# A change to a kernel

A Trainium2 kernel in raw Bass. Each change is traced through the code before it is run; then its result is given, and at the end why.

## The inputs

From the reference program:

~~~python
D_MODEL = 1024
BATCH = 1
SEQ = 256
DEPTH = 2
POOL_WINDOWS = (2, 4, 8, 16)
POOL_GROUP = 128
POOL_WIDTH = POOL_GROUP * len(POOL_WINDOWS)
ATTN_HEADS = 8
HEAD_DIM = 64
ATTN_WIDTH = ATTN_HEADS * HEAD_DIM
MOBA_BLOCK = 256
MOBA_TOPK = 3
Q_CHUNK = 64
RNN_BLOCKS = 10
RNN_BLOCK = 128
RNN_WIDTH = RNN_BLOCKS * RNN_BLOCK
RNN_CONV = 4
RG_C = 8.0
D_FF = 2816
FFN_CONV = 3
EPS = 1e-6
NEG_INF = -1e30
N_EVEN = (DEPTH + 1) // 2
N_ODD = DEPTH // 2
N_MIXERS = 2
N_SSD_LAYERS = (DEPTH + N_MIXERS - 1) // N_MIXERS
N_MLA_LAYERS = DEPTH // N_MIXERS
N_SUBLAYERS = 3
FFN_RES_WEIGHT = 0.5
NORM_EPS = 1e-6
SSD_EXPAND = 2
D_INNER = SSD_EXPAND * D_MODEL
SSD_HEAD_DIM = 64
SSD_HEADS = D_INNER // SSD_HEAD_DIM
SSD_GROUPS = 8
SSD_HEADS_PER_GROUP = SSD_HEADS // SSD_GROUPS
SSD_STATE = 128
SSD_CONV = 5
SSD_CHUNK = 128
SSD_CONV_CH = D_INNER + 2 * SSD_GROUPS * SSD_STATE
SSD_IN = D_INNER + SSD_CONV_CH + 2 * SSD_HEADS
SSD_NORM_GROUP = D_INNER // SSD_GROUPS
MLA_HEADS = 16
def setup_inputs(seed=0):
    out = dict(first_inputs(seed))
    for name, value in second_inputs(seed + 1).items():
        if name != "x":
            out[name + "_2"] = value
    return out
def setup_inputs(seed=0):
    import zlib
    import numpy as np
    out = dict(_drawn_inputs(seed))
    spreads = {}
    factors = {'pa_q_gain': 4.872,
     'pa_k_gain': 5.288,
     'rg_conv_b': 2.82,
     'rg_b_a': 8.0,
     'rg_b_x': 8.0,
     'ffn_conv_b': 4.939,
     'ssd_conv_b_2': 7.462,
     'ssd_d_2': 8.0,
     'ssd_norm_g_2': 3.054,
     'mla_q_norm_g_2': 8.0,
     'mla_kv_norm_g_2': 7.453,
     'mla_q_head_g_2': 8.0,
     'mla_k_head_g_2': 8.0}
    for name, (base, spread) in spreads.items():
        noise = np.random.default_rng([zlib.crc32(name.encode()), seed]).standard_normal(out[name].shape)
        drawn = base * np.exp(spread * noise) if base else spread * noise
        out[name] = jnp.asarray(drawn.astype(out[name].dtype))
    for name, factor in factors.items():
        out[name] = (out[name] * factor).astype(out[name].dtype)
    return out
~~~

## The kernel

This version passes the check below. Parts that the changes do not touch are left out, as marked.

~~~python
from contextlib import ExitStack
import numpy as np
import concourse.bass as bass
from concourse import mybir
F32 = mybir.dt.float32
F32R = mybir.dt.float32r
I32 = mybir.dt.int32
BF16 = mybir.dt.bfloat16
ALU = mybir.AluOpType
ACT = mybir.ActivationFunctionType
AX = mybir.AxisListType
P = 128
T = 256
# ... lines 14 to 21 left out
RNN = 10
HEADS1, HD1 = 8, 64
SSD_H, SSD_G = 32, 8
MLA_H = 16
EPS = 1e-6
DMA_SCRATCH = 8192
MASKED = -(2.0 ** 100)
STAGES = [("pa_in", 8), ("pa_out", 4), ("f0_up", 22), ("f0_down", 11),
# ... lines 30 to 34 left out
N0, _n = {}, 0
for _name, _s in STAGES:
    N0[_name] = _n
    _n += _s
NSLABS = _n
SLABS = dict(STAGES)
# ... lines 41 to 60 left out
for _name, _s in [("nmix0", 8), ("nmix1", 8), ("nffn0", 8), ("nffn1", 8), ("pool_scale", 4),
# ... lines 62 to 66 left out
                  ("snorm", 16), ("mqn", 3), ("mkn", 2), ("mqh", 1), ("mkh", 1), ("inv_freq", 1)]:
# ... lines 68 to 71 left out
for _name, _s in [("ident", 128), ("ones", 128), ("pair64", 128), ("rows96", 128),
# ... lines 73 to 84 left out
class Steps:
# ... lines 86 to 91 left out
    def wait(self, n):
        self.eng.wait_ge(self.sem, n if self.off is None else self.off + n)
    def link(self, ins):
        self.wait(self.put(ins))
# ... lines 96 to 100 left out
def plus(a, i, k):
    return a if i is None else i * k + a
def build(nc, x, slabs, par, con, tab, small, cvec, pos, wmod, out):
    with ExitStack() as ctx:
# ... lines 105 to 120 left out
        A1 = sb("A1", [P, 16, T])
        A2 = sb("A2", [P, 16, T])
        S = sb("S", [P, 4096])
        PAR = sb("PAR", [P, NPAR])
# ... lines 125 to 129 left out
        MOD = sb("MOD", [P, 2 * 72])
# ... lines 131 to 134 left out
        tiny = sb("tiny", [P, 256])
# ... lines 136 to 138 left out
        cols = sb("cols", [P, 4, 64])
# ... lines 140 to 146 left out
        EX = over("EX", [P, 2, 6, P], F32, hh_at + 16 * T * 4)
# ... lines 148 to 150 left out
        SW = A2[:, 0:12, :].rearrange("p a (b c) -> p (a b) c", c=P)
        INV = A2[:, 12:16, :]
        DIST = A1[:, 8:10, :].rearrange("p a t -> p (a t)")
        VT1 = A1[:, 10:14, :].rearrange("p (k a) t -> p k (a t)", k=2)
        VT2 = A2[:, 0:8, :].rearrange("p (k a) t -> p k (a t)", k=2)
        KPS, KR = A2[:, 8, :], A2[:, 9, :]
# ... lines 157 to 160 left out
        bank = [ctx.enter_context(nc.psum_tensor(f"bank{b}", [P, 512], F32)) for b in range(8)]
        names = """par_loaded late_loaded hi_ready lo_ready slab_used even_evacuated odd_evacuated
            x_ready h_ready pair_summed resid_ready squares_ready squares_folded sum_ready norm_ready
            diag_ready spread_ready scaled_ready xh_ready lin_ready gelu_ready first_queries vec_steps act_steps pool_steps
            identr_ready cond_ready cond_loaded mod_summed mod_taken mod_ready zero_ready
            angle_ready table_ready decay_z decay_u decay_l c4_ready
            qk_squares qk_sum qk_var qk_norm v_kept v_turned vt_ready pooled pool_mixed pool_kept
            cat_hi scores_ready shift_ready exp_ready prob_ready turn_ready turned_ready
            head_ready head_kept
# ... lines 170 to 176 stand in the diff
        q = {name: sem(name) for name in names}
        raw_loaded = [sem(f"raw_loaded{k}") for k in range(RAW)]
        mod_loaded = [sem(f"mod_loaded{k}") for k in range(2)]
        evacuated = (q["even_evacuated"], q["odd_evacuated"])
        block = ctx.enter_context(nc.Block())
        def col(name, k=0, i=None, step=0):
            at = COL[name] + k
            return PAR[:, at:at + 1] if i is None else PAR[:, bass.ds(i * step + at, 1)]
# ... lines 185 to 188 left out
        ident, ones = con_mat("ident"), con_mat("ones")
# ... lines 190 to 192 left out
        def _(sp):
# ... lines 194 to 196 left out
            def load(k, n, i=None):
                sp.wait_ge(q["lo_ready"], plus(2 * (n - RAW + 1), i, 2 * RAW))
                src = slabs[n] if i is None else slabs[i * RAW + n]
# ... lines 200 to 213 left out
        def _(pe):
            mm = nc.tensor.matmul
            def three(dst, n, j, xh, xl, start):
                k = n % SPLIT
                wh, wl = hi[:, k, j * P:(j + 1) * P], lo[:, k, j * P:(j + 1) * P]
                mm(dst, wh, xh, start=start, stop=False, skip_group_check=True)
                mm(dst, wh, xl, start=False, stop=False, skip_group_check=True)
                return mm(dst, wl, xh, start=False, stop=False, skip_group_check=True)
            def up_slab(stage, s, i=None):
                n = N0[stage] + s
                if s >= 4 or i is not None:
# ... lines 225 to 232 left out
            def first_up_slab(stage, preps):
                n = N0[stage]
# ... lines 235 to 241 left out
            def up_stage(stage, preps, between=None):
                loops = SLABS[stage] // 4 - 1 if SLABS[stage] >= 16 and between is None else 0
                first_up_slab(stage, preps)
                for s in range(1, 4 if loops else SLABS[stage]):
                    up_slab(stage, s)
                    if between is not None:
                        between(s)
                if loops:
# ... lines 250 to 252 left out
                    for s in range(4 + 4 * loops, SLABS[stage]):
                        up_slab(stage, s)
            def down_slab(stage, s, i=None):
                n = N0[stage] + s
                pe.wait_ge(q["h_ready"], plus(HID[stage] + s + 1, i, 4))
                for kk in range(2):
                    pe.wait_ge(q["lo_ready"], plus(2 * n + kk + 1, i, 8))
                    for m in range(KD):
                        if i is None:
                            xh, xl = HH[:, 2 * s + kk, :], HL[:, 2 * s + kk, :]
                        else:
                            xh = HH[:, bass.ds(i * 8 + 2 * s + kk, 1), :].rearrange("p a t -> p (a t)")
                            xl = HL[:, bass.ds(i * 8 + 2 * s + kk, 1), :].rearrange("p a t -> p (a t)")
# ... lines 266 to 272 stand in the diff
                       skip_group_check=True)
                loops = SLABS[stage] // 4 if SLABS[stage] > 8 else 0
                if loops:
                    with pe.Fori(0, loops) as i:
# ... lines 277 to 282 stand in the diff
                pe.wait_ge(q["h_ready"], HID[stage] + s + 1)
                pe.wait_ge(q["lo_ready"], 2 * n + 2)
                for m in range(KD):
                    for kk in range(2):
                        last = three(bank[4 + m // 2][:, m % 2 * T:(m % 2 + 1) * T], n, kk * KD + m,
                                     HH[:, 2 * s + kk, :], HL[:, 2 * s + kk, :], start=False)
                    if m % 2 and m < KD - 1:
                        last.then_inc(q["pair_summed"], 1)
                last.then_inc(q["slab_used"], 1)
            norms = [0]
            def norm(bank_of_sums=3):
# ... lines 294 to 297 left out
                for m in (0, 1, 6, 7):
                    if m >= 6:
                        pe.wait_ge(q["squares_ready"], 8 * k + m + 1)
                    for j in range(2):
                        last = mm(sums[:, j:j + 1], S[:, m * T + j * P:m * T + (j + 1) * P], ones[:, 0:1],
                                  start=(m == 0 and j == 0), stop=False, skip_group_check=True)
                last.then_inc(q["sum_ready"], 1)
                pe.wait_ge(q["diag_ready"], k + 1)
                mm(bank[4][:, 0:T], ones, R[:, 0:T], start=True, stop=True).then_inc(q["spread_ready"], 1)
            def attention(done, heads, query, key, value, pairs):
                def scores(h):
                    if h >= 2:
                        pe.wait_ge(q["exp_ready"], done + h - 1)
                    for j in range(2):
                        last = mm(bank[h % 2][:, j * T:(j + 1) * T], query(h, j), key(h),
                                  start=(j == 0), stop=(j == 1), skip_group_check=True)
                    last.then_inc(q["scores_ready"], 1)
                def turn(h):
# ... lines 316 to 318 left out
                    for k in range(2):
                        for j in range(2):
                            at = (h % 2) * 512 + j * T + k * P
                            last = nc.tensor.transpose(bank[2 + h % 2][:, k * T + j * P:k * T + (j + 1) * P],
                                                       S[:, at:at + P], ident)
                    last.then_inc(q["turn_ready"], 1)
                def output(h):
                    pe.wait_ge(q["turned_ready"], done + h + 1)
                    pair, row = h // 2, h % 2 * 64
                    if row == 0 and pair >= 2:
                        pe.wait_ge(q["head_kept"], pairs + pair - 1)
                    for k in range(2):
                        at = 1024 + (h % 2) * 512 + k * T
                        last = mm(bank[4 + pair % 2][row:row + 64, 0:T], value(h, k),
                                  S[:, at:at + T], start=(k == 0), stop=(k == 1), skip_group_check=True)
# ... lines 334 to 345 left out
            def qk_sum(s):
                pe.wait_ge(q["qk_squares"], s - 1)
                mm(bank[2 + s][:, :], con_mat("pair64"), S[:, (s - 2) * 512:(s - 1) * 512],
# ... lines 349 to 352 left out
            for j in range(2):
                for v in range(4):
                    last = nc.tensor.transpose(bank[2 + j][:, v * P:(v + 1) * P],
                                               VRAW[:, v, j * P:(j + 1) * P], ident)
            last.then_inc(q["v_turned"], 1)
            pe.wait_ge(q["vt_ready"], 1)
            attention(0, HEADS1,
                      lambda h, j: A1[h % 2 * 64:h % 2 * 64 + 64, h // 2, j * P:(j + 1) * P],
                      lambda h: A1[h % 2 * 64:h % 2 * 64 + 64, 4 + h // 2, :],
# ... lines 362 to 364 left out
            for g in range(4):
                last = mm(bank[6 + g // 2][:, g % 2 * T:(g % 2 + 1) * T], SW[:, g, :],
                          UP[:, 0, g, PAD:PAD + T], start=(g % 2 == 0), stop=(g % 2 == 1),
                          skip_group_check=True)
# ... lines 369 to 372 left out
            down_stage("f0_down")
            norm()
            def gates(s):
# ... lines 376 to 379 left out
                mm(bank[4 + s % 2][:, 0:T], SW[:, 4 + s, :], S[:, at:at + T], start=True, stop=False,
                   skip_group_check=True)
                mm(bank[4 + s % 2][:, T:2 * T], SW[:, 14 + s, :], S[:, at:at + T], start=False,
                   stop=True, skip_group_check=True).then_inc(q["ri_ready"], 1)
            up_stage("rg_in", 4, lambda s: gates(s - 1) if s >= 1 else None)
            gates(RNN - 1)
            down_stage("rg_out")
            norm()
            up_stage("f1_up", 5)
            down_stage("f1_down")
            norm()
            up_stage("g00_up", 6)
            down_stage("g00_down")
            norm()
            def turn_x(r):
                if r >= 4:
                    pe.wait_ge(q["xs_turned"], r - 3)
                for v in range(4):
                    last = nc.tensor.transpose(bank[4 + r % 4][:, v * P:(v + 1) * P],
                                               XS[:, r // 2 * 4 + v, r % 2 * P:(r % 2 + 1) * P], ident)
                last.then_inc(q["xs_turn"], 1)
            def ssd_between(s):
# ... lines 402 to 406 left out
                if s == 22:
                    pe.wait_ge(q["exponents_ready"], 1)
                    pe.wait_ge(q["xs_turned"], 8)
                    for v in range(4):
                        src = S[0:64, 2048 + (v // 2) * T + v % 2 * P:2048 + (v // 2) * T + v % 2 * P + P]
                        last = nc.tensor.transpose(bank[4][:, v * 64:(v + 1) * 64], src,
                                                   CN[0:64, CON["ident"]:CON["ident"] + 64])
                    last.then_inc(q["col_turn"], 1)
            up_stage("ssd_in", 7, ssd_between)
            def expo(h):
                if h >= 2:
                    pe.wait_ge(q["decay_ready"], h - 1)
                b = 2 + 2 * (h % 2)
                for d, (spans, mask) in enumerate([(((0, 0, T), (T, P, P)), 0), (((0, 0, P), (P, 0, T)), 1)]):
                    sel = identr[0:64, 32 * d + h:32 * d + h + 1].to_broadcast([64, P])
                    first = True
                    for at, t0, w in spans:
                        for part in range(2):
                            mm(bank[b + d][:, at:at + w], sel, acr[:, part, t0:t0 + w], start=first,
                               stop=False, skip_group_check=True)
                            first = False
                    for at in (0, T):
                        last = mm(bank[b + d][:, at:at + P], identr[:, :], maskr[:, mask * P:(mask + 1) * P],
                                  start=False, stop=False, skip_group_check=True)
                last.then_inc(q["expo_ready"], 1)
            def cb(g):
                if g >= 2:
                    pe.wait_ge(q["mt_ready"], 4 * (g - 1))
                for j in range(2):
                    last = mm(bank[g % 2][:, j * T:(j + 1) * T], A2[:, g, j * P:(j + 1) * P], A2[:, 8 + g, :],
                              start=(j == 0), stop=(j == 1), skip_group_check=True)
                last.then_inc(q["cb_ready"], 1)
            pe.wait_ge(q["even_evacuated"], EV0["ssd_in"] + 13)
            pe.wait_ge(q["odd_evacuated"], OD0["ssd_in"] + 12)
            pe.wait_ge(q["cols_ready"], 1)
# ... lines 442 to 469 stand in the diff
            norm()
            up_stage("g10_up", 9)
            down_stage("g10_down")
            norm()
            up_stage("mla_in", 10)
            pe.wait_ge(q["lat_kept"], 3)
            for k in range(3):
                mm(bank[4][:, 0:T], ones, S[:, k * T:(k + 1) * T], start=(k == 0), stop=False,
                   skip_group_check=True)
            for k in range(3, 5):
                mm(bank[4][:, T:2 * T], ones, S[:, k * T:(k + 1) * T], start=False, stop=False,
                   skip_group_check=True)
            mm(bank[5][:, 0:T], con_mat("rope_rows"), S[:, 5 * T:6 * T], start=True,
               stop=True).then_inc(q["lat_sum"], 1)
            pe.wait_ge(q["pe_scaled"], 1)
            mm(bank[6][:, 0:T], con_mat("rope_sum"), A1[:, 5, :], start=True,
               stop=True).then_inc(q["rope_summed"], 1)
            pe.wait_ge(q["x_ready"], 88)
            def mq_sum(u):
# ... lines 489 to 491 left out
                mm(bank[4 + u % 2][:, :], con_mat("rows96"), S[:, u % 2 * 512:u % 2 * 512 + 512],
                   start=True, stop=True).then_inc(q["mq_sum"], 1)
            for s in range(4):
                n = N0["mla_uq"] + s
# ... lines 496 to 511 left out
            def mk_sum(u):
# ... lines 513 to 517 left out
                mm(bank[4 + u % 2][:, :], CN[0:64, CON["ones"]:CON["ones"] + P],
                   S[0:64, u % 2 * 512:u % 2 * 512 + 512], start=True, stop=True).then_inc(q["mk_sum"], 1)
            for s in range(2):
                n = N0["mla_ukv"] + s
# ... lines 522 to 535 left out
            for r in range(4):
# ... lines 537 to 540 left out
                for v in range(8):
                    last = nc.tensor.transpose(bank[6 + r % 2][:, v * 64:(v + 1) * 64],
                                               A1[64:P, 8 * half + v, j * P:(j + 1) * P],
                                               CN[64:P, CON["ident"] + 64:CON["ident"] + P])
# ... lines 545 to 554 left out
            down_stage("g11_down")
        @block.scalar
        def _(act):
            f = nc.scalar.activation
            def split_hi(n, i=None):
# ... lines 560 to 564 left out
                for h in range(2):
                    at = slice(h * HALF, (h + 1) * HALF)
                    f(hi[:, n % SPLIT, at], raw[:, n % RAW, at], ACT.Copy).then_inc(q["hi_ready"], 1)
            def down_stage(stage, between={}):
                loops = SLABS[stage] // 4 if SLABS[stage] > 8 and not between else 0
                if loops:
                    with act.Fori(0, loops) as i:
                        for s in range(4):
                            split_hi(N0[stage] + s + 2, i)
                for s in range(4 * loops, SLABS[stage] - 1):
                    split_hi(N0[stage] + s + 2)
                    if s in between:
                        between[s]()
            norms = [0]
            def norm(stage, layer=0, shift=None, bank_of_sums=3, then=None):
                k = norms[0]
                norms[0] += 1
                f(tiny[:, 61:62], tiny[:, 60:61], ACT.Sqrt)
                for m, w in ((0, 2), (2, 2), (4, 2), (6, 1), (7, 1)):
                    if k:
                        act.wait_ge(q["resid_ready"], 8 * (k - 1) + m + w)
                    f(S[:, m * T:(m + w) * T], X[:, m:m + w, :].rearrange("p a t -> p (a t)"),
                      ACT.Square).then_inc(q["squares_ready"], w)
                act.wait_ge(q["sum_ready"], k + 1)
                f(tiny[:, 52:54], bank[bank_of_sums][:, 0:2], ACT.Sqrt, scale=1.0 / D,
                  bias=tiny[:, 59:60]).then_inc(q["norm_ready"], 1)
                split_hi(N0[stage] + 1)
                for kt in range(KD):
                    act.wait_ge(q["scaled_ready"], 8 * k + kt + 1)
                    if shift is None:
                        f(XH[:, kt, :], S[:, kt * T:(kt + 1) * T], ACT.Copy).then_inc(q["xh_ready"], 1)
                    else:
                        f(XH[:, kt, :], S[:, kt * T:(kt + 1) * T], ACT.Identity,
                          bias=MOD[:, 72 * layer + shift + kt:72 * layer + shift + kt + 1]).then_inc(q["xh_ready"], 1)
                if then is not None:
                    f(tiny[:, 61:62], tiny[:, 60:61], then)
            def conv_ffn(stage, layer):
                def pair(p, i=None):
                    b = p % 2
                    for side in range(2):
# ... lines 605 to 609 left out
                        for m in range(2):
                            k = 2 * p + m + 22 * side
                            last = f(S[:, b * 1024 + side * 512 + m * T:b * 1024 + side * 512 + (m + 1) * T],
                                     bank[n % 4][:, m * T:(m + 1) * T], ACT.Identity,
                                     scale=col(f"fconv{layer}", 88 + k, i, 4),
                                     bias=col(f"fconvb{layer}", k, i, 4))
# ... lines 616 to 626 left out
            def gated_ffn(stage):
                def pair(p, i=None):
# ... lines 629 to 643 left out
            def attention(done, heads, scale, scores, cat, pairs):
                def exps(h):
# ... lines 646 to 648 left out
                    for j in range(2):
                        at = h % 2 * 512 + j * T
                        last = f(S[:, at:at + T], scores(h, j), ACT.Exp, scale=scale,
                                 bias=tiny[:, h % 2 * 8 + 2 + j:h % 2 * 8 + 3 + j],
                                 accum_out=tiny[:, h % 2 * 8 + 4 + j:h % 2 * 8 + 5 + j])
                    last.then_inc(q["exp_ready"], 1)
                def keep_pair(p):
                    act.wait_ge(q["head_ready"], done + 2 * p + 2)
                    f(cat(p), bank[4 + p % 2][:, 0:T], ACT.Copy).then_inc(q["head_kept"], 1)
                exps(0)
                for h in range(heads):
# ... lines 660 to 665 left out
                    f(S[:, at:at + 512], bank[2 + h % 2][:, :], ACT.Copy).then_inc(q["turned_ready"], 1)
# ... lines 667 to 681 left out
            for s in range(8):
                split_hi(s + 2)
                act.wait_ge(q["slab_used"], s + 1)
                if s < 2:
                    if s == 0:
                        act.wait_ge(q["pool_steps"], 1)
                    f(UP[:, 0, 2 * s:2 * s + 2, PAD:PAD + T],
                      bank[s % 4][:, :].rearrange("p (a t) -> p a t", a=2), ACT.Copy).then_inc(evacuated[s % 2], 1)
                elif s < 6:
                    f(S[:, (s - 2) * 512:(s - 1) * 512], bank[s % 4][:, :],
                      ACT.Square).then_inc(q["qk_squares"], 1)
                else:
                    f(VRAW[:, 2 * (s - 6):2 * (s - 5), :],
                      bank[s % 4][:, :].rearrange("p (a t) -> p a t", a=2), ACT.Copy).then_inc(evacuated[s % 2], 1)
                if 3 <= s <= 6:
                    at = 2048 + (s - 3) * 512
                    act.wait_ge(q["qk_var"], s - 2)
                    f(S[:, at:at + 512], S[:, at:at + 512], ACT.Sqrt).then_inc(q["qk_norm"], 1)
            act.wait_ge(q["v_turned"], 1)
            for j in range(2):
                last = f(VT1[:, j, :], bank[2 + j][:, :], ACT.Copy)
# ... lines 703 to 707 left out
            for g in range(4):
                last = f(CAT1[:, g, :], bank[6 + g // 2][:, g % 2 * T:(g % 2 + 1) * T], ACT.Copy,
                         scale=col("pool_scale", g))
# ... lines 711 to 714 left out
            for s in range(3):
                split_hi(N0["pa_out"] + s + 2)
            norm("f0_up", bank_of_sums=6, then=ACT.Gelu_apprx_tanh)
            conv_ffn("f0_up", 0)
            def softplus_1():
                f(tiny[:, 20:30], col_span("lam", 10), ACT.Abs).then_inc(q["act_steps"], 1)
                act.wait_ge(q["act_steps"], 2)
                f(tiny[:, 20:30], tiny[:, 20:30], ACT.Exp, scale=-1.0).then_inc(q["decay_z"], 1)
                f(tiny[:, 50:51], col("a_log"), ACT.Exp).then_inc(q["decay_z"], 1)
            def softplus_2():
                act.wait_ge(q["decay_u"], 1)
                f(tiny[:, 40:50], tiny[:, 30:40], ACT.Ln).then_inc(q["decay_l"], 1)
            down_stage("f0_down", {3: softplus_1, 4: softplus_2})
            norm("rg_in", then=ACT.Gelu_apprx_tanh)
            def gate_tanhs(s):
                act.wait_ge(q["ri_ready"], s + 1)
                f(A1[:, s, :], bank[4 + s % 2][:, 0:T], ACT.Tanh, scale=0.5,
                  bias=c4[:, 2 * RNN + s:2 * RNN + s + 1])
                f(S[:, 512 + s % 2 * T:512 + (s % 2 + 1) * T], bank[4 + s % 2][:, T:2 * T], ACT.Tanh,
                  scale=0.5, bias=c4[:, 3 * RNN + s:3 * RNN + s + 1]).then_inc(q["it_ready"], 1)
            act.wait_ge(q["c4_ready"], 1)
            for s in range(RNN):
                n = N0["rg_in"] + s
# ... lines 738 to 742 left out
                f(S[:, s % 2 * T:(s % 2 + 1) * T], bank[n % 4][:, T:2 * T], ACT.Identity,
                  scale=col("rconv", 30 + s), bias=col("rconvb", s)).then_inc(q["lin_ready"], 1)
# ... lines 745 to 748 left out
            for s in range(RNN):
                at = 1024 + s * T
                f(S[:, at:at + T], A1[:, s, :], ACT.Tanh, scale=c4[:, s:s + 1],
                  bias=c4[:, s:s + 1]).then_inc(q["act_steps"], 1)
                act.wait_ge(q["act_steps"], 2 + RNN + s + 1)
                f(A1[:, s, :], A1[:, s, :], ACT.Exp, scale=c4[:, RNN + s:RNN + s + 1],
                  bias=c4[:, RNN + s:RNN + s + 1]).then_inc(q["rg_exp"], 1)
            for s in range(RNN):
                at = 1024 + s * T
                act.wait_ge(q["rg_arg"], s + 1)
                f(S[:, at:at + T], S[:, at:at + T], ACT.Sqrt).then_inc(q["rg_root"], 1)
            down_stage("rg_out")
            norm("f1_up", then=ACT.Gelu_apprx_tanh)
            conv_ffn("f1_up", 1)
            down_stage("f1_down")
# ... lines 764 to 769 left out
            down_stage("g00_down", {4: rope_table})
            norm("ssd_in", 0, 24, then=ACT.Silu)
            def ssd_silu(s):
                e, v = up_count("ssd_in", s)
                act.wait_ge(e, v)
                dst = (A2 if s < 8 else XS)[:, 2 * (s % 8):2 * (s % 8) + 2, :]
                f(dst, S[:, s % 2 * 512:(s % 2 + 1) * 512].rearrange("p (a t) -> p a t", a=2),
                  ACT.Silu).then_inc(q["silu_ready"], 1)
            for s in range(25):
                n = N0["ssd_in"] + s
                split_hi(n + 2)
                act.wait_ge(q["slab_used"], n + 1)
                if s < 16:
                    if s >= 2:
                        act.wait_ge(q["silu_ready"], s - 1)
                    for m in range(2):
                        last = f(S[:, s % 2 * 512 + m * T:s % 2 * 512 + (m + 1) * T],
                                 bank[n % 4][:, m * T:(m + 1) * T], ACT.Identity,
                                 scale=col("sconv", 64 + 2 * s + m), bias=col("sconvb", 2 * s + m))
# ... lines 789 to 791 left out
                elif s == 16:
                    ssd_silu(15)
                    f(S[0:64, 2048:2304], bank[n % 4][0:64, 0:T], ACT.Identity,
                      bias=PAR[0:64, COL["dt_bias"]:COL["dt_bias"] + 1]).then_inc(evacuated[0], 1)
                else:
                    f(A1[:, 2 * (s - 17):2 * (s - 16), :],
                      bank[n % 4][:, :].rearrange("p (a t) -> p a t", a=2), ACT.Silu).then_inc(evacuated[s % 2], 1)
                if s == 17:
                    act.wait_ge(evacuated[0], EV0["ssd_in"] + 9)
                    f(S[0:64, 2304:2560], S[0:64, 2048:2304], ACT.Abs).then_inc(q["act_steps"], 1)
                    act.wait_ge(q["act_steps"], 2 + 2 * RNN + 1)
                    f(S[0:64, 2304:2560], S[0:64, 2304:2560], ACT.Exp, scale=-1.0).then_inc(q["dt_z"], 1)
                if s == 18:
# ... lines 805 to 810 stand in the diff
                    act.wait_ge(q["mt_ready"], h - 1)
                b, E = 2 + 2 * (h % 2), EX[:, h % 2]
                f(E[:, 0:2, :].rearrange("p a t -> p (a t)"), bank[b][:, 0:T], ACT.Exp, bias=cols[:, 2, h:h + 1])
# ... lines 814 to 830 stand in the diff
            down_stage("ssd_out")
            norm("g01_up", 0, 48, then=ACT.Silu)
            gated_ffn("g01_up")
            down_stage("g01_down")
            act.wait_ge(q["mod_ready"], 2)
            norm("g10_up", 1, 0, then=ACT.Silu)
            gated_ffn("g10_up")
            down_stage("g10_down")
            norm("mla_in", 1, 24)
            for s in range(3):
                n = N0["mla_in"] + s
                split_hi(n + 2)
                act.wait_ge(q["slab_used"], n + 1)
                two = bank[n % 4][:, :].rearrange("p (a t) -> p a t", a=2)
                f(A1[:, 2 * s:2 * s + 2, :], two, ACT.Copy).then_inc(evacuated[s % 2], 1)
                f(S[:, 2 * s * T:2 * (s + 1) * T].rearrange("p (a t) -> p a t", a=2), two,
                  ACT.Square).then_inc(q["lat_kept"], 1)
            act.wait_ge(q["lat_var"], 1)
            f(R[:, :], R[:, :], ACT.Sqrt).then_inc(q["lat_root"], 1)
            for k in range(5):
                act.wait_ge(q["lat_scaled"], k + 1)
                f(XH[:, k, :], A1[:, k, :], ACT.Copy).then_inc(q["lat_hi"], 1)
            def mq_root(u):
                act.wait_ge(q["mq_var"], u + 1)
                at = 2048 + u % 2 * 512
                f(S[:, at:at + 512], S[:, at:at + 512], ACT.Sqrt).then_inc(q["mq_root"], 1)
            for u in range(8):
                n = N0["mla_uq"] + u // 2
# ... lines 859 to 867 left out
                f(S[:, u % 2 * 512:u % 2 * 512 + 512], src[:, :], ACT.Square)
                f(S[:, 1024 + u % 2 * 512:1536 + u % 2 * 512], src[:, :], ACT.Copy,
                  scale=col("mqh")).then_inc(q["mq_kept"], 1)
            mq_root(6)
            mq_root(7)
            def mk_root(u):
                act.wait_ge(q["mk_var"], u + 1)
                at = 2048 + u % 2 * 512
                f(S[:, at:at + 512], S[:, at:at + 512], ACT.Sqrt).then_inc(q["mk_root"], 1)
            for u in range(8):
                n = N0["mla_ukv"] + u // 4
# ... lines 879 to 888 left out
                f(S[0:64, u % 2 * 512:u % 2 * 512 + 512], src[0:64, :], ACT.Square)
                f(A1[64:P, 2 * u:2 * u + 2, :], src[64:P, :].rearrange("p (a t) -> p a t", a=2),
                  ACT.Copy).then_inc(q["mk_kept"], 1)
            mk_root(7)
            act.wait_ge(q["mk_ready"], 8)
            attention(HEADS1, MLA_H, 96 ** -0.5,
                      lambda h, j: bank[h % 2][:, j * T:(j + 1) * T],
                      lambda p: A1[:, p, :], HEADS1 // 2)
            act.wait_ge(q["head_kept"], 12)
            cat_hi(A1)
            for s in range(3):
                split_hi(N0["mla_out"] + s + 2)
            norm("g11_up", 1, 48, 6, ACT.Silu)
            gated_ffn("g11_up")
            down_stage("g11_down")
        @block.vector
        def _(dve):
            v = nc.vector
            step = Steps(dve, q["vec_steps"])
            stt = v.scalar_tensor_tensor
            def two(ap, a=2):
                return ap.rearrange("p (a t) -> p a t", a=a)
            def split_lo(n, i=None, halves=(0, 1)):
                if n >= NSLABS:
                    return
                for h in halves:
                    dve.wait_ge(q["hi_ready"], plus(2 * n + h + 1, i, 8))
                    at = slice(h * HALF, (h + 1) * HALF)
                    v.tensor_tensor(lo[:, n % SPLIT, at], raw[:, n % RAW, at],
                                    hi[:, n % SPLIT, at].bitcast(F32), ALU.subtract).then_inc(q["lo_ready"], 1)
            def down_stage(stage, between={}):
                loops = SLABS[stage] // 4 if SLABS[stage] > 8 and not between else 0
                if loops:
                    with dve.Fori(0, loops) as i:
                        for s in range(4):
                            split_lo(N0[stage] + s + 2, i)
                for s in range(4 * loops, SLABS[stage] - 2):
                    split_lo(N0[stage] + s + 2)
                    if s in between:
                        between[s]()
            def fold_squares(k):
                for pair in (1, 2):
                    dve.wait_ge(q["squares_ready"], 8 * k + 2 * pair + 2)
                    last = v.tensor_tensor(S[:, 0:2 * T], S[:, 0:2 * T], S[:, 2 * pair * T:2 * (pair + 1) * T],
                                           ALU.add)
                    if pair == 1:
                        step.link(last)
                last.then_inc(q["squares_folded"], 1)
            def residual(stage, gate=None, more=True):
                following = N0[stage] + SLABS[stage]
                if stage in HID:
                    split_lo(following, halves=(0,))
                for k in range(4):
                    if k == 3 and more:
                        fold_squares(norms[0])
                    if stage in HID:
# ... lines 945 to 947 left out
                        else:
                            dve.wait_ge(q["slab_used"], N0[stage] + SLABS[stage])
# ... lines 950 to 1011 left out
            def hidden(buf, stage, p, i=None, made=None):
# ... lines 1013 to 1017 left out
                v.tensor_tensor(hl, two(buf), hh.bitcast(F32), ALU.subtract).then_inc(q["h_ready"], 1)
            def conv_ffn(stage, layer, gelus):
                def pair(p, i=None):
# ... lines 1021 to 1053 left out
            def gated_ffn(stage):
                def gated_pair(p, i=None):
# ... lines 1056 to 1069 left out
                    v.tensor_copy(hh, two(buf)).then_inc(evacuated[1], 1)
                    e, val = up_count(stage, 2 * p + 1)
                    dve.wait_ge(e, plus(val, i, 2))
                    v.tensor_tensor(hl, two(buf), hh.bitcast(F32), ALU.subtract).then_inc(q["h_ready"], 1)
# ... lines 1074 to 1081 left out
            def attention(done, heads, scale, slopes=None):
                def maxima(h):
# ... lines 1084 to 1095 left out
                    v.tensor_scalar(t[:, 2:4], t[:, 0:2], -scale, None, ALU.mult).then_inc(q["shift_ready"], 1)
# ... lines 1097 to 1138 left out
            for s in range(8):
                split_lo(s + 2)
                if 3 <= s <= 6:
# ... lines 1142 to 1145 left out
                    v.reciprocal(S[:, at:at + 512], S[:, at:at + 512]).then_inc(q["qk_var"], 1)
# ... lines 1147 to 1173 left out
            for s in range(RNN):
                n = N0["rg_in"] + s
                split_lo(n + 2)
                dve.wait_ge(q["lin_ready"], LIN["rg_in"] + s + 1)
                for tap in (1, 2, 3):
                    zt = S[:, s % 2 * T + tap:(s % 2 + 1) * T]
                    last = stt(out=zt, in0=bank[n % 4][:, T:2 * T - tap], scalar=col("rconv", (3 - tap) * 10 + s),
# ... lines 1181 to 1187 left out
            for s in range(RNN):
                a, th, sq = A1[:, s, :], S[:, 1024 + s * T:1280 + s * T], S[:, 3584 + s % 2 * T:3840 + s % 2 * T]
                dve.wait_ge(q["rg_exp"], s + 1)
                step.link(v.tensor_tensor(sq, a, a, ALU.mult))
                stt(out=th, in0=sq, scalar=1.0, in1=th, op0=ALU.add, op1=ALU.mult).then_inc(q["rg_arg"], 1)
            dve.wait_ge(q["ix_ready"], RNN)
            for s in range(RNN):
                a, th = A1[:, s, :], S[:, 1024 + s * T:1280 + s * T]
# ... lines 1196 to 1203 left out
            down_stage("rg_out")
# ... lines 1205 to 1208 left out
            down_stage("f1_down")
# ... lines 1210 to 1212 left out
            def angles_1():
                step.link(v.tensor_copy(CS[:, :], posi[:, :]))
                step.link(v.tensor_scalar(CS[:, :], CS[:, :], col("inv_freq"), None, ALU.mult))
# ... lines 1216 to 1218 left out
            def angles_2():
                for part in TURN:
                    step.link(stt(out=CS[:, :], in0=R[:, 0:T], scalar=-part, in1=CS[:, :], op0=ALU.mult, op1=ALU.add))
# ... lines 1222 to 1227 left out
            down_stage("g00_down", {1: angles_1, 3: angles_2, 5: rope_table})
            residual("g00_down", 0)
            norm("ssd_in", 8, 24)
            for s in range(25):
                n = N0["ssd_in"] + s
                split_lo(n + 2)
                if s < 16:
                    dve.wait_ge(q["lin_ready"], LIN["ssd_in"] + s + 1)
                    marks = [0, 0]
                    for k, d in ((0, 2), (1, 1), (3, -1), (4, -2)):
                        for m in range(2):
# ... lines 1239 to 1246 left out
                            last = stt(out=zt, in0=src, scalar=col("sconv", 32 * k + 2 * s + m), in1=zt,
# ... lines 1248 to 1260 left out
                if s == 20:
# ... lines 1262 to 1265 left out
                    step.link(v.tensor_scalar(t2, y, tiny[0:64, 50:51], -1.0, ALU.mult, ALU.mult))
# ... lines 1267 to 1273 left out
            dve.wait_ge(q["col_turn"], 1)
            v.tensor_copy(cols[:, 0:2, :], bank[4][:, 0:128].rearrange("p (a t) -> p a t", a=2))
            v.tensor_scalar(cols[:, 2:4, :], bank[4][:, 128:256].rearrange("p (a t) -> p a t", a=2), -1.0, None,
                            ALU.mult).then_inc(q["cols_ready"], 1)
            dve.wait_ge(q["cols_ready"], 1)
            def gate_y(pair):
                t = S[:, 2048 + pair % 2 * T:2048 + (pair % 2 + 1) * T]
# ... lines 1281 to 1286 stand in the diff
                dve.wait_ge(q["decay_ready"], h + 1)
# ... lines 1288 to 1295 stand in the diff
                step.wait(m5)
                step.link(stt(out=E[:, 3, :], in0=E[:, 3, :], scalar=cols[:, 1, h:h + 1], in1=E[:, 5, :],
                              op0=ALU.mult, op1=ALU.add))
                if h % 4 == 0:
                    dve.wait_ge(q["cb_ready"], g + 1)
                if h >= 2:
                    dve.wait_ge(q["y_ready"], h - 1)
                v.tensor_tensor(MT[:, h % 2], E[:, 0:4, :].rearrange("p (j a) t -> p j (a t)", j=2),
                                two(bank[g % 2][:, :]), ALU.mult).then_inc(q["mt_ready"], 1)
# ... lines 1305 to 1325 stand in the diff
            gated_ffn("g01_up")
            modulation(1)
            down_stage("g01_down")
            residual("g01_down", 16)
            norm("g10_up", 24, 72)
            gated_ffn("g10_up")
            down_stage("g10_down")
            residual("g10_down", 24)
            norm("mla_in", 32, 96)
            for s in range(3):
                split_lo(N0["mla_in"] + s + 2)
            dve.wait_ge(q["lat_sum"], 1)
            v.tensor_scalar(R[:, 0:T], bank[4][:, 0:T], 1.0 / 384, EPS, ALU.mult, ALU.add)
            step.link(v.tensor_scalar(R[:, T:2 * T], bank[4][:, T:2 * T], 1.0 / 256, EPS, ALU.mult, ALU.add))
            v.reciprocal(R[:, :], R[:, :]).then_inc(q["lat_var"], 1)
            step.link(v.tensor_copy(KPS, bank[5][:, 0:T]))
            v5 = A1[:, 5, :]
            step.link(v.tensor_scalar(v5, v5, col("mkh"), None, ALU.mult))
            v.tensor_tensor(v5, v5, CS[:, :], ALU.mult).then_inc(q["pe_scaled"], 1)
            dve.wait_ge(q["lat_root"], 1)
            for k in range(5):
                g = col("mqn", k) if k < 3 else col("mkn", k - 3)
                rr = R[:, 0:T] if k < 3 else R[:, T:2 * T]
                stt(out=A1[:, k, :], in0=A1[:, k, :], scalar=g, in1=rr, op0=ALU.mult,
                    op1=ALU.mult).then_inc(q["lat_scaled"], 1)
            for k in range(5):
                dve.wait_ge(q["lat_hi"], k + 1)
                v.tensor_tensor(XL[:, k, :], A1[:, k, :], XH[:, k, :].bitcast(F32),
# ... lines 1354 to 1358 left out
            for u in range(8):
                if u % 2 == 0:
                    split_lo(N0["mla_uq"] + u // 2 + 2)
# ... lines 1362 to 1364 left out
                step.link(v.tensor_scalar(r, bank[4 + u % 2][:, :], 1.0 / 96, EPS, ALU.mult, ALU.add))
                v.reciprocal(r, r).then_inc(q["mq_var"], 1)
                step.link(v.tensor_tensor(two(t), two(t), over_two(CS[:, :]), ALU.mult))
                dve.wait_ge(q["mq_root"], u + 1)
                v.tensor_tensor(QH[:, 2 * u:2 * u + 2, :], two(t), two(r), ALU.mult).then_inc(q["mq_ready"], 1)
            for u in range(8):
                if u % 4 == 0:
                    split_lo(N0["mla_ukv"] + u // 4 + 2)
                r = S[:, 2048 + u % 2 * 512:2560 + u % 2 * 512]
                dve.wait_ge(q["mk_sum"], u + 1)
                step.link(v.tensor_tensor(two(r), two(bank[4 + u % 2][:, :]), over_two(KPS), ALU.add))
                step.link(v.tensor_scalar(r, r, 1.0 / 96, EPS, ALU.mult, ALU.add))
                v.reciprocal(r, r).then_inc(q["mk_var"], 1)
                dve.wait_ge(q["mk_root"], u + 1)
                stt(out=KH[0:64, 2 * u:2 * u + 2, :], in0=two(bank[u % 4][0:64, :]),
                    scalar=PAR[0:64, COL["mkh"]:COL["mkh"] + 1], in1=two(r[0:64, :]), op0=ALU.mult, op1=ALU.mult)
                v.tensor_tensor(KH[64:P, 2 * u:2 * u + 2, :], over_two(KR[64:P, :]), two(r[64:P, :]),
# ... lines 1382 to 1387 left out
            cat_lo(A1)
# ... lines 1389 to 1391 left out
            down_stage("g11_down")
            residual("g11_down", 40, more=False)
        @block.gpsimd
        def _(pool):
# ... lines 1396 to 1400 left out
            pool.dma_start(A2[:, 0:12, :].rearrange("p a t -> p (a t)"), small).then_inc(q["late_loaded"], 16)
            pool.dma_start(A2[:, 12:16, :].rearrange("p a t -> p (a t)"), tab[:, 0:4 * T]).then_inc(q["late_loaded"], 16)
# ... lines 1403 to 1424 left out
            def unit(k, n, i, layer, load):
# ... lines 1426 to 1433 left out
                dst = (modp[:, local, :] if i is None else
                       modp[:, bass.ds(i * 2 + local, 1), :].rearrange("p a s -> p (a s)"))
                g.tensor_tensor(dst, w[:, 0:16], w[:, 16:32], ALU.add).then_inc(q["mod_summed"], 1)
                if load:
                    pool.wait_ge(q["mod_summed"], plus(n + 1, i, 2))
                    src = wmod[n + 2] if i is None else wmod[i * 2 + (n + 2)]
# ... lines 1440 to 1562 left out
~~~

## The check

Each version is built for the chip and then run in the instruction-level simulator with its race detector on. The run must end, and the outputs must be finite and agree with the reference within bounds. A version can fail by a data race, a semaphore race, a deadlock, NaN or inf, wrong values, a read of memory that it has not written, or a refusal by the build. The simulator fills memory that was never written with NaN and refuses most reads of bytes that still belong to an earlier tile.

## Change 1, to the kernel above

~~~diff
--- before.py
+++ after.py
@@ -170,7 +170,7 @@
             ri_ready it_ready ix_ready rg_exp rg_arg rg_root
             silu_ready dt_kept dt_z dt_u dt_log exponents_ready xs_turn xs_turned
             col_turn cols_ready cb_ready expo_ready decay_ready mt_ready y_ready yz_ready
-            ysq_ready ysum_ready yvar_ready yroot_ready yn_ready yh_ready
+            ysq_ready ysum_ready ysum_kept yroot_ready ydiag_ready yspread_ready yn_ready yh_ready decay_made
             lat_kept lat_sum lat_var lat_root lat_scaled lat_hi pe_scaled rope_summed rope_kept
             mq_kept mq_sum mq_var mq_root mq_ready mk_kept mk_sum mk_var mk_root mk_ready
             mv_turn mv_turned out_stored""".split()
@@ -266,7 +266,7 @@
                         last = three(bank[4 + m // 2][:, m % 2 * T:(m % 2 + 1) * T], n, kk * KD + m,
                                      xh, xl, start=False)
                 return last.then_inc(q["slab_used"], 1)
-            def down_stage(stage):
+            def down_stage(stage, before=None):
                 pe.wait_ge(q["h_ready"], HID[stage] + 1)
                 for b in range(4, 8):
                     mm(bank[b][:, 0:2], zero[:, :], zero[:, 0:2], start=True, stop=False,
@@ -277,6 +277,8 @@
                         for s in range(4):
                             down_slab(stage, s, i)
                 for s in range(4 * loops, SLABS[stage] - 1):
+                    if before is not None:
+                        before(s)
                     down_slab(stage, s)
                 s = SLABS[stage] - 1
                 n = N0[stage] + s
@@ -442,28 +444,39 @@
             pe.wait_ge(q["identr_ready"], 1)
             cb(0)
             expo(0)
+            expo(1)
+            def group_sums(g, b):
+                pe.wait_ge(q["ysq_ready"], g + 1)
+                for k in range(2):
+                    for j in range(2):
+                        at = g % 2 * 512 + k * T + j * P
+                        last = mm(bank[b][:, T + j:T + j + 1], S[:, at:at + P], ones[:, 0:1],
+                                  start=(k == 0 and j == 0), stop=(k == 1), skip_group_check=True)
+                return last
             for h in range(SSD_H):
-                if h + 1 < SSD_H:
-                    expo(h + 1)
+                if h + 2 < SSD_H:
+                    expo(h + 2)
                 if h % 4 == 0 and h // 4 + 1 < SSD_G:
                     cb(h // 4 + 1)
-                pe.wait_ge(q["mt_ready"], h + 1)
                 pair, row = h // 2, h % 2 * 64
                 if row == 0 and pair >= 2:
                     pe.wait_ge(q["yz_ready"], pair - 1)
+                if row == 0 and pair % 2 and pair >= 3:
+                    group_sums((pair - 3) // 2, 6 + pair % 2)
+                pe.wait_ge(q["mt_ready"], h + 1)
                 for j in range(2):
                     last = mm(bank[6 + pair % 2][row:row + 64, 0:T], XST[:, j, pair, row:row + 64],
                               MT[:, h % 2, j, :], start=(j == 0), stop=(j == 1), skip_group_check=True)
                 last.then_inc(q["y_ready"], 1)
-            for g in range(SSD_G):
-                pe.wait_ge(q["ysq_ready"], g + 1)
-                for k in range(2):
-                    last = mm(bank[g // 2][:, g % 2 * T:(g % 2 + 1) * T], ones,
-                              S[:, (2 * g + k) * T:(2 * g + k + 1) * T], start=(g % 2 == 0 and k == 0),
-                              stop=(k == 1), skip_group_check=True)
-                if g % 2:
-                    last.then_inc(q["ysum_ready"], 1)
-            down_stage("ssd_out")
+            group_sums(SSD_G - 1, 6).then_inc(q["ysum_ready"], 1)
+            def spread(g):
+                pe.wait_ge(q["ydiag_ready"], g + 1)
+                if g >= 4:
+                    pe.wait_ge(q["yn_ready"], g - 3)
+                mm(bank[g % 4][:, 0:T], ones, A2[:, g, :], start=True, stop=True).then_inc(q["yspread_ready"], 1)
+            for g in range(4):
+                spread(g)
+            down_stage("ssd_out", lambda s: [spread(2 * s + 4), spread(2 * s + 5)] if s < 2 else None)
             norm()
             up_stage("g01_up", 8)
             down_stage("g01_down")
@@ -805,6 +818,10 @@
                     act.wait_ge(q["dt_u"], 1)
                     f(S[0:64, 2816:3072], S[0:64, 2560:2816], ACT.Ln).then_inc(q["dt_log"], 1)
             act.wait_ge(q["cols_ready"], 1)
+            def group_squares(g):
+                act.wait_ge(q["yz_ready"], 2 * g + 2)
+                f(S[:, g % 2 * 512:(g % 2 + 1) * 512].rearrange("p (a t) -> p a t", a=2),
+                  A1[:, 2 * g:2 * g + 2, :], ACT.Square).then_inc(q["ysq_ready"], 1)
             for h in range(SSD_H):
                 act.wait_ge(q["expo_ready"], h + 1)
                 if h >= 2:
@@ -814,17 +831,16 @@
                 f(E[:, 3, :], bank[b][:, T:T + P], ACT.Exp, bias=cols[:, 3, h:h + 1])
                 f(E[:, 4, :], bank[b + 1][:, 0:P], ACT.Exp, bias=cols[:, 2, 32 + h:33 + h])
                 f(E[:, 2:6:3, :], bank[b + 1][:, P:3 * P].rearrange("p (a t) -> p a t", a=2), ACT.Exp,
-                  bias=cols[:, 3, 32 + h:33 + h]).then_inc(q["decay_ready"], 1)
-            for g in range(SSD_G):
-                act.wait_ge(q["yz_ready"], 2 * g + 2)
-                if g == 0:
-                    act.wait_ge(q["yz_ready"], 16)
-                f(S[:, 2 * g * T:2 * (g + 1) * T].rearrange("p (a t) -> p a t", a=2),
-                  A1[:, 2 * g:2 * g + 2, :], ACT.Square).then_inc(q["ysq_ready"], 1)
-            for b in range(4):
-                act.wait_ge(q["yvar_ready"], b + 1)
-                v = A2[:, 2 * b:2 * b + 2, :]
-                f(v, v, ACT.Sqrt).then_inc(q["yroot_ready"], 1)
+                  bias=cols[:, 3, 32 + h:33 + h]).then_inc(q["decay_made"], 1)
+                act.wait_ge(q["decay_made"], h + 1)
+                f(E[:, 1, :], E[:, 1, :], ACT.Copy, scale=cols[:, 0, h:h + 1])
+                f(E[:, 2, :], E[:, 2, :], ACT.Copy, scale=cols[:, 1, 32 + h:33 + h]).then_inc(q["decay_ready"], 1)
+                if h % 4 == 2 and h >= 6:
+                    group_squares((h - 6) // 4)
+            group_squares(SSD_G - 1)
+            f(tiny[:, 61:62], tiny[:, 60:61], ACT.Sqrt)
+            act.wait_ge(q["ysum_kept"], 1)
+            f(tiny[:, 80:96], tiny[:, 64:80], ACT.Sqrt, scale=1.0 / 256, bias=tiny[:, 59:60]).then_inc(q["yroot_ready"], 1)
             for g in range(SSD_G):
                 act.wait_ge(q["yn_ready"], g + 1)
                 f(HH[:, 2 * g:2 * g + 2, :], A1[:, 2 * g:2 * g + 2, :], ACT.Copy).then_inc(q["yh_ready"], 1)
@@ -1281,6 +1297,8 @@
                 dve.wait_ge(q["y_ready"], 2 * pair + 2)
                 step.link(stt(out=t, in0=XS[:, pair, :], scalar=col("skip", pair),
                               in1=bank[6 + pair % 2][:, 0:T], op0=ALU.mult, op1=ALU.add))
+                if pair % 2 and pair >= 3:
+                    v.tensor_copy(tiny[:, 61 + pair:63 + pair], bank[6 + pair % 2][:, T:T + 2])
                 v.tensor_tensor(A1[:, pair, :], A1[:, pair, :], t, ALU.mult).then_inc(q["yz_ready"], 1)
             for h in range(SSD_H):
                 E, g = EX[:, h % 2], h // 4
@@ -1288,8 +1306,6 @@
                 a = v.tensor_scalar(E[:, 4, :], E[:, 4, :], cols[:, 0, 32 + h:33 + h], None, ALU.mult)
                 m4 = step.put(a)
                 m5 = step.put(v.tensor_scalar(E[:, 5, :], E[:, 5, :], cols[:, 1, 32 + h:33 + h], None, ALU.mult))
-                v.tensor_scalar(E[:, 1, :], E[:, 1, :], cols[:, 0, h:h + 1], None, ALU.mult)
-                v.tensor_scalar(E[:, 2, :], E[:, 2, :], cols[:, 1, 32 + h:33 + h], None, ALU.mult)
                 step.wait(m4)
                 stt(out=E[:, 0, :], in0=E[:, 0, :], scalar=cols[:, 0, h:h + 1], in1=E[:, 4, :],
                     op0=ALU.mult, op1=ALU.add)
@@ -1305,21 +1321,32 @@
                 if h % 2 == 0 and h:
                     gate_y(h // 2 - 1)
             gate_y(15)
-            for b in range(4):
-                r = A2[:, 2 * b:2 * b + 2, :]
-                dve.wait_ge(q["ysum_ready"], b + 1)
-                step.link(v.tensor_scalar(r, two(bank[b][:, :]), 1.0 / 256, EPS, ALU.mult, ALU.add))
-                v.reciprocal(r, r).then_inc(q["yvar_ready"], 1)
-            for g in range(SSD_G):
-                dve.wait_ge(q["yroot_ready"], g // 2 + 1)
-                for k in (2 * g, 2 * g + 1):
-                    last = stt(out=A1[:, k, :], in0=A1[:, k, :], scalar=col("snorm", k), in1=A2[:, g, :],
-                               op0=ALU.mult, op1=ALU.mult)
-                last.then_inc(q["yn_ready"], 1)
-            for g in range(SSD_G):
+            dve.wait_ge(q["ysum_ready"], 1)
+            v.tensor_copy(tiny[:, 78:80], bank[6][:, T:T + 2]).then_inc(q["ysum_kept"], 1)
+            dve.wait_ge(q["yroot_ready"], 1)
+            step.link(v.reciprocal(tiny[:, 96:112], tiny[:, 80:96]))
+            def diagonal(g):
+                for j in range(2):
+                    last = v.tensor_scalar(A2[:, g, j * P:(j + 1) * P], ident,
+                                           tiny[:, 96 + 2 * g + j:97 + 2 * g + j], None, ALU.mult)
+                last.then_inc(q["ydiag_ready"], 1)
+            def group_rest(g):
                 dve.wait_ge(q["yh_ready"], g + 1)
                 v.tensor_tensor(HL[:, 2 * g:2 * g + 2, :], A1[:, 2 * g:2 * g + 2, :],
                                 HH[:, 2 * g:2 * g + 2, :].bitcast(F32), ALU.subtract).then_inc(q["h_ready"], 1)
+            diagonal(0)
+            diagonal(1)
+            for g in range(SSD_G):
+                if g + 2 < SSD_G:
+                    diagonal(g + 2)
+                dve.wait_ge(q["yspread_ready"], g + 1)
+                for k in (2 * g, 2 * g + 1):
+                    last = stt(out=A1[:, k, :], in0=A1[:, k, :], scalar=col("snorm", k), in1=bank[g % 4][:, 0:T],
+                               op0=ALU.mult, op1=ALU.mult)
+                last.then_inc(q["yn_ready"], 1)
+                if g:
+                    group_rest(g - 1)
+            group_rest(SSD_G - 1)
             down_stage("ssd_out")
             residual("ssd_out", 8)
             norm("g01_up", 16, 48)
~~~

### Trace

1. The diff, hunk by hunk.
 - Names: `yvar_ready` goes. `ysum_kept`, `ydiag_ready`, `yspread_ready` and `decay_made` come in.
 - PE `down_stage`: an optional `before(s)` ahead of each slab outside the loop but the last.
 - PE heads: `expo` runs two ahead. `group_sums` writes columns T:T+2 of bank 6 or 7. The `mt_ready` wait moves down. `spread` uses banks 0-3 and `A2[:, g]`.
 - ACT heads: `group_squares` into S columns 0:1024. Two scaled copies of E slots 1 and 2 follow `decay_made`.
 - ACT tail: one Sqrt from tiny 64:80 into 80:96.
 - DVE `gate_y`: a copy of the sums into tiny. Two `tensor_scalar` on E slots 1 and 2 go.
 - DVE tail: reciprocal into tiny 96:112, diagonals into A2, scaling from PSUM, `group_rest`.

2. Names. Each added semaphore has one producer: `decay_made` and `yroot_ready` on ACT; `ysum_kept`, `ydiag_ready` on DVE; `yspread_ready` on PE. `ysum_ready` now rises once and is awaited at 1. No printed line still uses `yvar_ready`. The net growth is three semaphores.

3. Expo two ahead. `expo(h)` waits `decay_ready` >= h-1 and uses banks 2,3 or 4,5 by parity, so head h-2 must have left the banks. `expo(1)` has no wait and uses banks 4,5. Bank 4 was last read by the DVE copies ending in `cols_ready`, and bank 5 by the XS turns; PE has waited on `cols_ready` and `xs_turned` 8. At trip 0 `expo(2)` needs `decay_ready` 1, which ACT gives from `expo(0)` alone. At trip 29 `expo(31)` needs 30, from ACT head 29, whose `expo_ready` 30 was issued at trip 27. Trips 30 and 31 issue none. ACT head h waits `mt_ready` h-1, which needs y(h-4) at most; PE has passed that. The order closes.

4. E slots on ACT. The last Exp raises `decay_made`; ACT waits h+1 and scales slots 1 and 2 in place, so the same-engine read after write is ordered by a semaphore. The multipliers `cols[:, 0, h]` and `cols[:, 1, 32+h]` match the removed DVE lines. `decay_ready` rises on the second copy, so DVE sees all six slots. Slot 5 of `2:6:3` stays unscaled, as DVE still scales it. Copy with a column scale is already used for `pool_scale`. DVE keeps `m4` and `m5`.

5. Deadlock at the first group. ACT at h=6 raises `decay_ready` to 7, then waits `yz_ready` >= 2. `gate_y(1)` runs on DVE at h=4 after `mt_ready` 5 and needs `y_ready` 4, heads 0-3 on PE; head 3 needs only `mt_ready` 4. PE at h=6 first runs `expo(8)` on `decay_ready` 7, available, then `yz_ready` >= 2, then `ysq_ready` >= 1. ACT produces that without PE trip 6. Middle: at h=18 ACT squares group 3 on `yz_ready` 8, from `gate_y(7)` at DVE h=16; PE at h=18 is pair 9 and takes group 3. Last in the loop: h=30, group 6, `yz_ready` 14 from `gate_y(13)` at DVE h=28; pair 15 takes it. Group 7 follows the loops on both engines and needs `yz_ready` 16 from `gate_y(15)`, which needs only `y_ready` 32. No cycle.

6. Can `group_squares(g)` overwrite an S half still being read by `group_sums(g-2)`? g=2 waits `yz_ready` 6, hence `gate_y(5)` and y of pair 5. `group_sums(0)` is queued at pair 3, earlier on PE, and the Trainium skill says matmuls start and complete in program order. In general the read sits at pair 2g-1 and the wait rests on pair 2g+1. Closed. `gate_y` uses 2048:2560, disjoint from 0:1024. Which bytes MT, acr and maskr take is left out; S itself is a separate allocation and `EX` lies over the hidden buffer. The dropped `yz_ready` 16 wait is explained by the old squares reaching 2048:2560.

7. Sums sharing a bank with y. Bank 7 at pair 3: PE waits `yz_ready` 2, so `gate_y(1)` has read bank 7. `group_sums` starts once at k=0, j=0; column T+1 finds its bit clear and overwrites, and k=1 adds to both. Then y matmuls with `start` at j=0 clear the bits of quadrants 0-1, later 2-3. Are the sums lost? The Trainium skill's PSUM page says `first_mm` clears bits and not data, and unwritten bytes stay readable. No later matmul writes T:T+2 before the DVE read. `gate_y(3)` waits `y_ready` 8, later in PE order, and copies to tiny 64:66. Its following multiply raises `yz_ready`, which pair 5 awaits (4) before touching bank 7. Pair 15 writes tiny 76:78.
 Group 7 goes to bank 6 after `ysq_ready` 8, so `gate_y(14)` is past; DVE copies it to 78:80 under `ysum_ready`. All 16 columns are written before the Sqrt, under `ysum_kept`. Uses of tiny 64:112 elsewhere fall in left-out lines; printed ones stay below 62.

8. Values. Each sum covers two tiles of 128 channels, 256 in all; scale 1/256, bias `tiny[:, 59:60]` as in `norm`, root, reciprocal. Row p of column 96+2g+j is token j*128+p. `diagonal` multiplies `ident` by it, and `ones` times that matrix puts each token's factor on every partition. The reciprocal is linked before the diagonals read it. `A2[:, g]` was last read by `cb`, long before `ysum_ready`.

9. Spread banks. Banks 0-1 were last read by DVE, 2-5 by ACT before `decay_ready` 32; `ydiag_ready` follows both through DVE's waits. `spread(4)` waits `yn_ready` 1, so bank 0 is read; `spread(7)` waits 4. The DVE scaling takes one PSUM input, which is legal.

10. Deadlock in the tail. DVE makes diagonals 0,1; trip 0 makes 2, trip 1 makes 3 then finishes `group_rest(0)`, giving the first `h_ready`. PE has issued spreads 0-3 by then and enters `down_stage`. `before(0)` needs `ydiag_ready` 5 and 6, made at DVE trips 2 and 3, which need spreads 2 and 3 only. Slab 0 needs the first `h_ready`. `before(1)` needs `ydiag_ready` 7 and 8 from trips 4 and 5, which need spreads 4 and 5. Trips 6 and 7 then have theirs. Slabs 0 and 1 of `ssd_out` were split at `ssd_in` trips 23 and 24. Sixteen hidden tiles make eight slabs, so `loops` is 0 and `before` runs.

11. Zeroing of banks 4-7 follows the first `h_ready`, after DVE's bank 6 copy and every `gate_y`. HH writes by ACT follow `yn_ready`, after all y matmuls; DVE subtracts under `yh_ready`. Nothing is unordered.

12. Forecast. No fault emerges on the printed lines. The riskiest access is the DVE read of columns T:T+2 in bank 7 after later starts on that bank; it closes because a start clears bits and not data, and because `yz_ready` guards reuse. The unseen placement of MT and of tiny 64:112 leaves some doubt. A pass is expected.

Verdict before the run: it passes the check (chance of passing: 80 in 100).

### Result

The version passed the check.

## Why change 1 passed

A near version deadlocked:

~~~text
DeadlockException: Deadlock detected!
simulate(): machine quiescent with 55 timeline(s) still parked — deadlock:
  core 0 I-12895: parked on SemWait { wait: SyncWait { sync_type: semaphore, id: 185, ant_name: Some("yn_ready"), wait_mode: sem_ge_imm, wait_value: Some(6), wait_reg: None }, receive_overhead_ns: 8 }
  core 0 I-16305: parked on SemWait { wait: SyncWait { sync_type: semaphore, id: 102, ant_name: Some("hi_ready"), wait_mode: sem_ge_imm, wait_value: Some(307), wait_reg: None }, receive_overhead_ns: 7 }
[cut]
~~~

From that version to this one:

~~~diff
--- before.py
+++ after.py
@@ -477,5 +477,5 @@
             for g in range(4):
                 spread(g)
-            down_stage("ssd_out", lambda s: spread(s + 4) if s < 4 else None)
+            down_stage("ssd_out", lambda s: [spread(2 * s + 4), spread(2 * s + 5)] if s < 2 else None)
             norm()
             up_stage("g01_up", 8)
@@ -1347,9 +1347,6 @@
                 if g:
                     group_rest(g - 1)
-                if g == 4:
-                    split_lo(N0["ssd_out"] + 2)
             group_rest(SSD_G - 1)
-            for s in range(1, SLABS["ssd_out"] - 2):
-                split_lo(N0["ssd_out"] + s + 2)
+            down_stage("ssd_out")
             residual("ssd_out", 8)
             norm("g01_up", 16, 48)
~~~

The tight place is the tail around `ssd_out`, where three queues feed each other. ACT runs `act.wait_ge(q["yn_ready"], g + 1)` for all eight groups before `down_stage("ssd_out")`, whose first `split_hi` makes the high half of slab `N0["ssd_out"] + 2`. DVE may therefore ask for that slab only after its last `yn_ready`.

The near version put `split_lo(N0["ssd_out"] + 2)` inside the group loop at `g == 4`, when `yn_ready` stood at 5. The message fits: one wait at `yn_ready` 6, which only ACT's trip g = 5 makes, and one at `hi_ready` 307 = 2·153 + 1, likely this `split_lo`. The message names neither engine. ACT waits for DVE's trip 5, and DVE waits for ACT's later `split_hi`.

Here the low halves come after `group_rest(SSD_G - 1)`, through `down_stage("ssd_out")`. That needs every spread issued before slab 2. `spread(2 * s + 4), spread(2 * s + 5)` for `s < 2` places spreads 4 to 7 ahead of slabs 0 and 1, whose low halves were made in `ssd_in` trips 23 and 24. With one spread per slab, `spread(7)` would follow slab 2, and late splits would close another cycle (not run). The rule, in-order queues with semaphore waits, is read from the code and the message.

On a chip. No chip run of this version is shown, and a pass in the simulator leaves that open.

The trace in hindsight. The forecast was right. Step 10 decided it: spreads 4 to 7 stand before slabs 0 and 1, and those slabs were "split at `ssd_in` trips 23 and 24", so DVE finishes its eight groups without needing a later split. It did not spell out that slab 2's high half comes only after ACT's eighth copy; its order covers that. Step 12 put the greatest risk on the sums in bank 7, whereas the near version broke in the tail. Step 2 lists `yroot_ready` among the added semaphores, but the kernel had it before the change; the step's count of three more is right. Steps 6 and 7 left open the placement of MT and of tiny 64:112, which rest on left-out lines; the pass settles both for the simulator.

To carry over. When work for a later stage is moved into or out of a loop that hands groups between engines, check that no engine waits inside the loop for something another engine produces only after finishing that loop. Check also that matmuls placed between slabs do not sit behind a slab whose operands are made after the loop.
